# A change to a kernel

A Trainium2 kernel in raw Bass. Each change is traced through the code before it is run; then its result is given, and at the end why.

## The inputs

From the reference program:

~~~python
D_MODEL = 1024
BATCH = 1
SEQ = 512
DEPTH = 1
N_MEM = 256
MLA_HEADS = 8
QK_NOPE = 64
QK_ROPE = 32
V_HEAD = 64
Q_LORA = 384
KV_LORA = 256
MLA_WIDTH = MLA_HEADS * V_HEAD
SSM_WIDTH = 512
SSM_GROUP = 16
SSM_GROUPS = SSM_WIDTH // SSM_GROUP
SSM_STATE = 64
DT_MIN = 1e-3
DT_MAX = 1e-1
MIX_WIDTH = MLA_WIDTH + SSM_WIDTH
IN_WIDTH = Q_LORA + KV_LORA + QK_ROPE + SSM_WIDTH
X_HEADS = 4
X_HEAD_DIM = D_MODEL // X_HEADS
N_KEYS = 128
N_EXPERTS = N_KEYS * N_KEYS
PEER_HEADS = 8
PEER_TOPK = 16
D_KEY = 256
HALF_KEY = D_KEY // 2
Q_BLOCK = 128
TOK_BLOCK = 128
ROPE_THETA = 10000.0
LN_EPS = 1e-5
RMS_EPS = 1e-6
ALPHA = (2 * DEPTH) ** 0.25
BETA = (8 * DEPTH) ** -0.25
kernel_name = "hybrid_mla_s5_peer_deepnorm_layer"
~~~

The reference program's inputs, by name, type and shape:

~~~text
x: float32 [1, 512, 1024]
mem: float32 [1, 256, 1024]
positions: int32 [1, 512]
w_in: float32 [1, 1024, 1184]
g_cq: float32 [1, 384]
w_uq: float32 [1, 384, 768]
g_ckv: float32 [1, 256]
w_ukv: float32 [1, 256, 1024]
lam_re: float32 [1, 32, 64]
lam_im: float32 [1, 32, 64]
log_dt: float32 [1, 32]
b_re: float32 [1, 32, 64, 16]
b_im: float32 [1, 32, 64, 16]
c_re: float32 [1, 32, 16, 64]
c_im: float32 [1, 32, 16, 64]
d_skip: float32 [1, 32, 16]
w_glu: float32 [1, 512, 512]
b_glu: float32 [1, 512]
g_mla_out: float32 [1, 512]
g_ssm_out: float32 [1, 512]
w_out: float32 [1, 1024, 1024]
ln1_g: float32 [1, 1024]
ln1_b: float32 [1, 1024]
xq: float32 [1, 1024, 1024]
xk: float32 [1, 1024, 1024]
xv: float32 [1, 1024, 1024]
xo: float32 [1, 1024, 1024]
ln2_g: float32 [1, 1024]
ln2_b: float32 [1, 1024]
w_query: float32 [1, 1024, 2048]
sub_keys1: float32 [1, 128, 128]
sub_keys2: float32 [1, 128, 128]
u_tab: float32 [1, 16384, 1024]
v_tab: float32 [1, 16384, 1024]
ln3_g: float32 [1, 1024]
ln3_b: float32 [1, 1024]
~~~

## The kernel

This version passes the check below. Parts that the changes do not touch are left out, as marked.

~~~python
import math
from contextlib import ExitStack
import numpy as np
import concourse.bass as bass
from concourse import mybir
F32 = mybir.dt.float32
U32 = mybir.dt.uint32
I32 = mybir.dt.int32
ALU = mybir.AluOpType
ACT = mybir.ActivationFunctionType
AX = mybir.AxisListType
P = 128
D = 1024
T = 512
TC = 256
NC = T // TC
TB = TC // P
NTB = T // P
KD = D // P
M_MEM = 256
MB = M_MEM // P
H = 8
NOPE, ROPE, VH = 64, 32, 64
DQ = NOPE + ROPE
QL, KVL, SW = 384, 256, 512
XH = 4
G, NS, GC = 32, 64, 16
JT = G // 2
PH, NK, TOPK = 8, 128, 16
HK = PH * TOPK
ALPHA = 2.0 ** 0.25
MAGIC = 12582912.0
# ... lines 33 to 36 left out
PI_IN = 3.1415925
GELU_C = math.sqrt(2.0 / math.pi)
RB = 5
YBANK = 5
OB = 6
SLOTS = 4
SLOT = 2048
PW = 256
NSL = 8
DB = 4
CW = 6 * P + 32 + 16 + 1
def shape_constants():
# ... lines 49 to 60 left out
    c[0:32, 512:640] = np.tile(np.eye(32), (1, 4))
    c[0:32, 640:768] = np.tile(rot[0:32, 0:32], (1, 4))
# ... lines 63 to 67 left out
def bc(ap, axis, n):
    a = ap.unsqueeze(axis)
    shape = list(a.shape)
    shape[axis] = n
    return a.to_broadcast(shape)
# ... lines 73 to 123 left out
        for tb in range(TB):
            jobs += [(("ks", c, tb, g), "act") for g in range(4)]
    return jobs
JOBS = jobs_of_pe()
NUM = {name: n for n, (name, _) in enumerate(JOBS)}
EMPTIED = {}
# ... lines 130 to 150 left out
PIECES = weight_pieces()
PNUM = {p[0]: n for n, p in enumerate(PIECES)}
LANDED = {}
# ... lines 154 to 157 left out
def peer_items():
    out = [("u", 0, n) for n in range(HK // NSL)] + [("w", 0)]
    out += [("uv", 1, n) for n in range(2 * HK // NSL)] + [("w", 1), ("o", 0)]
    return out + [("v", 1, n) for n in range(HK // NSL)] + [("o", 1)]
# ... lines 162 to 180 left out
ITEMS = peer_items()
TICKS = chain_ticks()
LEFT_OVER = 6
def items_at_ticks():
    whole = sum(w for _, w in TICKS)
    n = len(ITEMS) - LEFT_OVER
    at, served, out = 0.0, 0, {}
    for key, w in TICKS:
        at += w
        upto = int(n * at / whole + 1e-6)
        out[key] = ITEMS[served:upto]
        served = upto
    return out, ITEMS[served:]
AT_TICK, LAST_ITEMS = items_at_ticks()
UNIT0 = {("u", 0): 0, ("uv", 1): 16, ("v", 1): 48, ("u", 2): 64, ("uv", 3): 80, ("v", 3): 112}
def build(nc, a, consts, out, stop=None):
    ctx = ExitStack()
    with ctx:
        def sb(name, cols, dt=F32, rows=P):
            return ctx.enter_context(nc.sbuf_tensor(name, [rows, cols], dt))
        def sem(name):
            return ctx.enter_context(nc.semaphore(name))
        ring = sb("weight_ring", SLOTS * SLOT)
        xcur_t = sb("xcur", NTB * D)
# ... lines 205 to 221 left out
        diag_t = sb("diag", 2 * DB * P)
        peer_t = sb("peer_small", 3 * 2 * HK + 3 * 2 * NSL)
# ... lines 224 to 228 left out
        ident = cst[:, 0:128]
# ... lines 230 to 237 left out
        xcur = xcur_t[:, :].rearrange("p (t d) -> p t d", t=NTB)
# ... lines 239 to 242 left out
        V = v_t[:, :].rearrange("p (t n) -> p t n", t=NTB)
# ... lines 244 to 246 left out
        BT = BT_t[:, :].rearrange("p (i c m) -> p i c m", i=2, c=4)
        CT = CT_t[:, :].rearrange("p (i j h) -> p i j h", i=2, j=JT)
# ... lines 249 to 265 left out
        PT = scratch[:, 3328:4352].rearrange("p (k t) -> p k t", k=NTB)
# ... lines 267 to 299 left out
        rowbuf = [rowbuf_t[:, D * s:D * (s + 1)] for s in range(NSL)]
        diag = diag_t[:, :].rearrange("p (q s m) -> p q s m", q=2, s=DB)
        hbuf = peer_t[:, 0:256].rearrange("p (q n) -> p q n", q=2)
        wbuf = peer_t[:, 256:512].rearrange("p (q n) -> p q n", q=2)
        gel = peer_t[:, 512:768].rearrange("p (q n) -> p q n", q=2)
        h8 = peer_t[:, 768:784].rearrange("p (q n) -> p q n", q=2)
        w8 = peer_t[:, 784:800].rearrange("p (q n) -> p q n", q=2)
# ... lines 307 to 316 left out
        psum = ctx.enter_context(nc.psum_tensor("banks", [P, 8, 512], F32))
        def bank_of(name):
            return psum[:, NUM[name] % RB, :]
# ... lines 320 to 332 left out
        dve_c = sem("dve_chain")
# ... lines 334 to 368 left out
        row_land = [sem("row_land%d" % i) for i in range(NSL)]
        u_done = sem("u_done")
        v_done = sem("v_done")
        stage_ok = sem("stage_ok")
        dots_ok = sem("dots_ok")
        w8_ok = sem("w8_ok")
        h_ok = sem("h_ok")
        h_act = sem("h_act")
        w_ok = sem("w_ok")
        diag_ok = sem("diag_ok")
        peer_out = sem("peer_out")
# ... lines 380 to 382 left out
        def wslot(name):
            n = PNUM[name]
            _, _, k, cols_, _ = PIECES[n]
            at = n % SLOTS * SLOT
            return ring[:, at:at + k * cols_].rearrange("p (k n) -> p k n", k=k)
        def wait_piece(eng, name):
            eng.wait_ge(w_land[PNUM[name] % SLOTS], LANDED[name])
            return wslot(name)
        def wait_emptied(eng, name):
            eng.wait_ge(emptied[JOBS[NUM[name]][1]], EMPTIED[name])
        def wait_job(eng, name):
            eng.wait_ge(pe_done, NUM[name] + 1)
        deep = {n: a[n][0].rearrange("(k p) n -> p k n", p=P) for n in ("w_in", "w_out", "w_query", "xq", "xk", "xv", "xo", "w_glu")}
        def piece_transfers(name):
# ... lines 397 to 409 left out
        def _(sp):
            def load_x(c):
                if c:
                    wait_job(sp, ("mem", 15))
                sp.dma_start(xcur[:, c * TB:(c + 1) * TB, :],
                             a["x"][0, c * TC:(c + 1) * TC, :].rearrange("(t p) d -> p t d", p=P)).then_inc(x_land, 16)
            def load_piece(n):
                name = PIECES[n][0]
                if n >= SLOTS:
                    wait_job(sp, PIECES[n - SLOTS][1])
                for dst, src in piece_transfers(name):
                    sp.dma_start(dst, src).then_inc(w_land[n % SLOTS], 16)
            sp.dma_start(cst[:, :], consts).then_inc(c_land, 16)
            sp.dma_start(rows[0:16, :], a["lam_re"][0].rearrange("(j g) q -> j (g q)", g=2)).then_inc(par_land, 16)
# ... lines 424 to 426 left out
            for name, n in (("g_ckv", 2), ("g_cq", 3), ("d_skip", 4), ("b_glu", 4), ("g_mla_out", 4), ("g_ssm_out", 4)):
                src = a[name][0].rearrange("g h -> (g h)") if name == "d_skip" else a[name][0]
                sp.dma_start(rows[at:at + n, :], src.rearrange("(c p) -> c p", p=P)).then_inc(par_land, 16)
                at += n
            load_x(0)
# ... lines 432 to 446 left out
            for tb in range(NTB):
                sp.wait_ge(fin_ok, tb + 1)
                sp.dma_start(out[0, tb * P:(tb + 1) * P, :], xcur[:, tb, :]).then_inc(out_land, 16)
            sp.wait_ge(out_land, 16 * NTB)
        def server(serve):
            left = [key for key, _ in TICKS]
            def tick(*key):
                if key in AT_TICK:
                    assert left.pop(0) == key, key
                    for item in AT_TICK[key]:
                        serve(*item)
            return tick
        @block.tensor
        def _(pe):
            order = iter(JOBS)
            def bank(name):
                assert next(order)[0] == name
                n = NUM[name]
                if n >= RB:
                    wait_emptied(pe, JOBS[n - RB][0])
                return psum[:, n % RB, :]
            def product(outp, pairs):
                for i, (l, r) in enumerate(pairs):
                    last = pe.matmul(outp, l, r, start=(i == 0), stop=(i == len(pairs) - 1))
                return last
            def add_rows(base, first, p, slots, i=0):
                for d, s in enumerate(slots):
                    pe.wait_ge(row_land[s], i * 16 + 16 * (base + 1))
                    row = rowbuf[s]
                    st = first and d == 0
                    pe.matmul(psum[:, OB, :], diag[:, p, d, :], row[:, 0:512], start=st, stop=False, skip_group_check=True)
                    pe.matmul(psum[:, OB + 1, :], diag[:, p, d, :], row[:, 512:D], start=st, stop=False,
                              skip_group_check=True).then_inc(v_done, 1)
            def serve_at(kind, tb, n, p, i=0):
                if kind not in ("uv", "v"):
                    return
                base = UNIT0[(kind, tb)] + n
                if kind == "uv":
                    if n == 0 and type(i) is int and tb > 1:
                        pe.wait_ge(peer_out, tb - 1)
                    pe.wait_ge(diag_ok, i + (HK * (tb - 1) // DB + n + 1))
                    add_rows(base, n == 0 and type(i) is int, p, (1, 3, 5, 7), i)
                elif kind == "v":
                    if n == 0 and type(i) is int:
                        pe.wait_ge(peer_out, tb)
                    for half in range(2):
                        pe.wait_ge(diag_ok, i * 2 + (HK * tb // DB + 2 * n + half + 1))
                        add_rows(base, n == 0 and type(i) is int and half == 0, half, range(4 * half, 4 * half + 4), i)
            def serve(kind, tb, n=0):
                serve_at(kind, tb, n, n % 2)
            tick = server(serve)
            def transposed(name, c, ready):
                for k in range(KD):
                    b = bank((name, c, k))
                    if k == 0:
                        ready()
                    for tb in range(TB):
                        last = pe.transpose(b[:, tb * P:(tb + 1) * P], xcur[:, c * TB + tb, k * P:(k + 1) * P], ident)
                    last.then_inc(pe_done, 1)
                    if k in (3, 7):
                        tick(name, c, k)
            def channels(name, w, j, act_in, depth):
                b = bank(name)
                product(b[:, 0:TC], [(w[:, k, j * P:(j + 1) * P], act_in(k)) for k in range(depth)]).then_inc(pe_done, 1)
            pe.wait_ge(c_land, 16)
            for c in range(NC):
                if c == 0:
                    pe.wait_ge(rows_ok, 1)
                    pe.transpose(bank(("cols",))[:, 0:69], rows[0:69, :], ident[0:69, 0:69]).then_inc(pe_done, 1)
                transposed("xT", c, lambda: pe.wait_ge(x_land, 16 * (c + 1)))
                if c == 0:
# ... lines 518 to 553 left out
                pe.matmul(b[:, 0:TC], rep, kraw[0:ROPE, :], start=True, stop=True)
                pe.matmul(b[:, TC:2 * TC], reprot, kraw[0:ROPE, :], start=True, stop=True).then_inc(pe_done, 1)
                if c == 0:
                    pe.wait_ge(bt_ok, 1)
# ... lines 558 to 593 left out
                def bu(j):
                    b = bank(("bu", c, j))
                    q, r = j // 4, j % 4
                    for i in range(2):
                        last = pe.matmul(b[:, i * TC:(i + 1) * TC], BT[32 * r:32 * r + 32, i, q, :],
                                         uT[32 * r:32 * r + 32, q, :], start=True, stop=True)
                    last.then_inc(pe_done, 1)
                def score(i):
                    h, qb = i // TB, i % TB
                    keys = (c * TB + qb + 1) * P
                    b = bank(("sc", c, i))
                    pe.matmul(b[:, 0:keys], qT[0:DQ, h, qb * P:(qb + 1) * P], kT[0:DQ, h, 0:keys],
                              start=True, stop=True).then_inc(pe_done, 1)
                def mem_kv(i):
                    b = bank(("mem", i))
                    w = wait_piece(pe, ("xk" if i < 8 else "xv", 0, i % 8 // 2))
                    if i < 8:
                        pairs = [(w[:, k, (i % 2) * P:(i % 2 + 1) * P], memT[:, k, :]) for k in range(KD)]
                    else:
                        pairs = [(memT[:, k, (i % 2) * P:(i % 2 + 1) * P], w[:, k, :]) for k in range(KD)]
                    product(b[:, 0:PW], pairs).then_inc(pe_done, 1)
# ... lines 615 to 631 left out
                def state_out(j):
                    q, r = j // 4, j % 4
                    yb = psum[:, YBANK, (q % 2) * TC:(q % 2 + 1) * TC]
                    pe.wait_ge(st_ok, c * JT + j + 1)
                    if r == 0 and 4 * c + q >= 1:
                        pe.wait_ge(y_ok, 4 * c + q)
                    product(yb[32 * r:32 * r + 32, :],
                            [(CT[:, i, j, :], sS[:, j % 2, i, :]) for i in range(2)]).then_inc(y_mm, 1)
# ... lines 640 to 691 left out
                def xscore(i):
                    h, tb = i // TB, i % TB
                    b = bank(("xs", c, i))
                    product(b[:, 0:M_MEM], [(qTx[:, 2 * h + dc, tb * P:(tb + 1) * P], kTx[:, 2 * h + dc, :]) for dc in range(2)]).then_inc(pe_done, 1)
                def xbehind(i):
                    b = bank(("xPT", c, i))
                    pe.wait_ge(xpn, c * XH * TB + i + 1)
                    for mb in range(MB):
                        last = pe.transpose(b[:, mb * P:(mb + 1) * P], Px[:, i % 2, mb * P:(mb + 1) * P], ident)
                    last.then_inc(pe_done, 1)
                    if i % TB == TB - 1:
                        h = i // TB
                        wait_emptied(pe, ("xPT", c, i))
                        for dc in range(2):
                            b = bank(("ox", c, h, dc))
                            product(b[:, 0:TC], [(vx[:, mb, (2 * h + dc) * P:(2 * h + dc + 1) * P], PTx[:, h % 2, mb, :]) for mb in range(MB)]).then_inc(pe_done, 1)
# ... lines 708 to 716 left out
                for n in range(4):
                    w = wait_piece(pe, ("xo", c, n))
                    for tb in range(TB):
                        b = bank(("xo", c, n, tb))
                        product(b[:, 0:PW], [(oTx[:, k, tb * P:(tb + 1) * P], w[:, k, :]) for k in range(KD)]).then_inc(pe_done, 1)
                    tick("xo", c, n)
                for tb in range(TB):
                    tick("ln2", c, tb)
                transposed("x2T", c, lambda: pe.wait_ge(ln_ok, 2 * TB * c + 2 * TB))
                wait_emptied(pe, ("x2T", c, KD - 1))
                for n in range(16):
                    if n % 2 == 0:
                        w = wait_piece(pe, ("wq", c, n // 2))
                    channels(("qq", c, n), w, n % 2, x_of, KD)
                    tick("qq", c, n)
                wait_emptied(pe, ("qq", c, 15))
                for tb in range(TB):
                    for g in range(4):
# ... lines 735 to 752 left out
        def _(act):
            chain = [0]
            def step(ins):
                ins.then_inc(act_c, 1)
                chain[0] += 1
                act.wait_ge(act_c, chain[0])
            order = iter([n for n, e in JOBS if e == "act"])
            def take(name, ops):
                assert next(order) == name, name
                wait_job(act, name)
                ops(bank_of(name)).then_inc(emptied["act"], 1)
            def take_exp(name, out_, scale, bias, total, signal, count):
                assert next(order) == name, name
                wait_job(act, name)
                b = bank_of(name)
                act.activation(out_, b[:, 0:out_.shape[1]], ACT.Exp, bias=bias, scale=scale, accum_out=total).then_inc(signal, 1)
                act.wait_ge(signal, count)
                act.sem_inc(emptied["act"], 1)
            def copy(dst, src):
                return act.copy(dst, src)
            devs = [0]
            def deviation():
                devs[0] += 1
                act.wait_ge(var_ok, devs[0])
                act.activation(std[:, 0:1], mv[:, 1:2], ACT.Sqrt, bias=kc[:, 1:2]).then_inc(std_ok, 1)
            loads = [0]
            def load_ln(g, b, after):
                if after:
                    act.wait_ge(ln_ok, after)
                act.dma_start(lngb[:, 0:D], a[g][0:1, :].to_broadcast([P, D])).then_inc(ln_land, 16)
                act.dma_start(lngb[:, D:2 * D], a[b][0:1, :].to_broadcast([P, D])).then_inc(ln_land, 16)
            def make_diag(batch, q, i, per, weights):
                if not isinstance(i, int) or batch >= 2:
                    act.wait_ge(v_done, i * (DB * per) + DB * (batch - 1))
                for d in range(DB):
                    last = act.mul(diag[:, q, d, :], ident, weights[:, d:d + 1])
                last.then_inc(diag_ok, 1)
            def serve(kind, tb, n=0):
                if kind == "w":
                    act.wait_ge(h_ok, tb + 1)
                    act.activation(gel[:, tb % 2, :], gel[:, tb % 2, :], ACT.Tanh, scale=GELU_C).then_inc(h_act, 1)
                elif kind == "uv":
                    if n == 0:
                        act.wait_ge(w_ok, tb)
                    make_diag(HK * (tb - 1) // DB + n, n % 2, 0, 1, wbuf[:, (tb - 1) % 2, DB * n:DB * (n + 1)])
                elif kind == "v":
                    if n == 0:
                        act.wait_ge(w_ok, tb + 1)
                    for half in range(2):
                        at = NSL * n + DB * half
                        make_diag(HK * tb // DB + 2 * n + half, half, 0, 2, wbuf[:, tb % 2, at:at + DB])
            staged = [0]
            def serve_loop(kind, tb, units):
                w0 = staged[0]
                wide, vt = (DB, tb - 1) if kind == "uv" else (NSL, tb)
                with act.Fori(1, units // 2) as m:
                    i = m * 2
                    for p in range(2):
                        act.copy(w8[:, p, 0:wide], wbuf[:, vt % 2, bass.ds(i * wide + wide * p, wide)]).then_inc(w8_ok, 1)
                        act.wait_ge(w8_ok, i + (w0 - 2 + p + 1))
                        for half in range(wide // DB):
                            q = p if kind == "uv" else half
                            make_diag(HK * vt // DB + wide // DB * p + half, q, i, wide // DB,
                                      w8[:, p, DB * half:DB * half + DB])
                staged[0] += units - 2
            tick = server(serve)
            load_ln("ln1_g", "ln1_b", 0)
# ... lines 820 to 827 left out
            step(act.activation(absr, red, ACT.Abs))
            act.activation(cosr, absr, ACT.Sin, scale=-1.0, bias=kc[:, 2:3]).then_inc(par_act, 1)
            act.wait_ge(par_dve, 4)
            f = ang[:, 0:512]
            act.activation(trig_t[:, 512:1024], f, ACT.Sin, scale=6.283185).then_inc(trig_ok, 1)
            step(act.activation(ang[:, 512:1024], f, ACT.Abs))
            act.activation(trig_t[:, 0:512], ang[:, 512:1024], ACT.Sin, scale=-6.283185, bias=kc[:, 2:3]).then_inc(trig_ok, 1)
            act.wait_ge(par_dve, 5)
            f = ang[:, 1024:1536]
            act.activation(ropeS, f, ACT.Sin).then_inc(trig_ok, 1)
            step(act.activation(ang[:, 1536:2048], f, ACT.Abs))
            act.activation(ropeC, ang[:, 1536:2048], ACT.Sin, scale=-1.0, bias=kc[:, 2:3]).then_inc(trig_ok, 1)
            for c in range(NC):
                tok = slice(c * TC, (c + 1) * TC)
                def transposed(name):
                    for k in range(KD):
                        take((name, c, k), lambda b: copy(actT[:, k, :], b[:, 0:TC]))
                        if k in (3, 7):
                            tick(name, c, k)
                if c:
                    wait_job(act, ("qq", c - 1, 15))
                transposed("xT")
                if c == 0:
# ... lines 851 to 863 left out
                    def ops(b):
                        act.activation(sq5[:, n, :], b[:, 0:TC], ACT.Square).then_inc(sq_ok, 1)
                        return copy(cT[:, n, :], b[:, 0:TC])
# ... lines 867 to 873 left out
                def ops(b):
                    act.activation(rms[:, 0:TC], b[:, 0:TC], ACT.Sqrt, scale=1.0 / KVL, bias=kc[:, 0:1])
                    return act.activation(rms[:, TC:2 * TC], b[:, TC:2 * TC], ACT.Sqrt, scale=1.0 / QL, bias=kc[:, 0:1])
# ... lines 877 to 882 left out
                    def ops(b):
                        copy(qT[0:NOPE, 2 * i, :], b[0:NOPE, 0:TC])
                        return copy(qT[0:NOPE, 2 * i + 1, :], b[NOPE:2 * NOPE, 0:TC])
# ... lines 886 to 888 left out
                    def ops(b):
                        copy(kT[0:NOPE, 2 * i, tok], b[0:NOPE, 0:TC])
                        return copy(kT[0:NOPE, 2 * i + 1, tok], b[NOPE:2 * NOPE, 0:TC])
# ... lines 892 to 896 left out
                def exps(i):
                    keys = (c * TB + i % TB + 1) * P
                    act.wait_ge(smax, c * JT + i + 1)
                    if i == 0:
                        act.wait_ge(q_ok, 2 * (c + 1))
                    if i >= 2:
                        wait_job(act, ("PT", c, i - 2))
                    take_exp(("sc", c, i), Pq[:, i % 2, 0:keys], DQ ** -0.5, nmax[:, i % 2:i % 2 + 1],
                             rsum[:, i % 2:i % 2 + 1], pexp, c * JT + i + 1)
# ... lines 906 to 930 left out
                act.wait_ge(gl_dve, 4 * c + 2)
                act.activation(g1, g1, ACT.Tanh, scale=GELU_C).then_inc(gl_act, 1)
                wait_emptied(act, ("pv", c, H - 1))
                wait_job(act, ("pv", c, H - 1))
# ... lines 935 to 943 left out
                act.wait_ge(gl_dve, 4 * c + 4)
                act.activation(g1, g2, ACT.Square, scale=0.5).then_inc(sqm, 1)
                for n in range(4):
                    last = act.mul(yT[:, n, :], g2[:, n * TC:(n + 1) * TC], kcol[:, 4 + n:5 + n])
# ... lines 948 to 960 left out
                def xexps(i):
                    act.wait_ge(xsmax, c * XH * TB + i + 1)
                    if i >= 2:
                        wait_job(act, ("xPT", c, i - 2))
                    take_exp(("xs", c, i), Px[:, i % 2, :], 1.0 / 16, nmax[:, 2 + i % 2:3 + i % 2],
                             rsum[:, 2 + i % 2:3 + i % 2], xexp, c * XH * TB + i + 1)
# ... lines 967 to 1014 left out
        def _(pool):
            chain = [0]
            def step(ins):
                ins.then_inc(pool_c, 1)
                chain[0] += 1
                pool.wait_ge(pool_c, chain[0])
            def gather(s, table, index):
                pool.indirect_dma_start(rowbuf[s], None, a[table][0], bass.IndirectOffsetOnAxis(index, 0)).then_inc(row_land[s], 16)
            def wait_buffer(kind, tb, n, s, i, dyn):
                d, v = pool.wait_ge, None
                if kind == "u":
                    if n == 0 and not dyn:
                        if tb:
                            pool.wait_ge(v_done, HK * tb - NSL + s + 1)
                    else:
                        pool.wait_ge(u_done, i * NSL + (HK * tb + NSL * (n - 1) + s + 1))
                elif kind == "uv":
                    if n == 0 and not dyn:
                        pool.wait_ge(u_done, HK * tb - NSL + s + 1)
                    elif s % 2 == 0:
                        pool.wait_ge(u_done, i * 4 + (HK * tb + 4 * (n - 1) + s // 2 + 1))
                    else:
                        pool.wait_ge(v_done, i * 4 + (HK * (tb - 1) + 4 * (n - 1) + s // 2 + 1))
                else:
                    if n == 0 and not dyn:
                        if s % 2 == 0:
                            pool.wait_ge(u_done, HK * (tb + 1) - 4 + s // 2 + 1)
                        else:
                            pool.wait_ge(v_done, HK * tb - 4 + s // 2 + 1)
                    else:
                        pool.wait_ge(v_done, i * NSL + (HK * tb + NSL * (n - 1) + s + 1))
            def serve(kind, tb, n=0):
                if kind in ("w", "o"):
                    return
                if n == 0 and kind != "v":
                    pool.wait_ge(route_ok, tb + 1)
                for s in range(NSL):
                    wait_buffer(kind, tb, n, s, 0, False)
                    if kind == "uv":
                        t_, hk = (tb, 4 * n + s // 2) if s % 2 == 0 else (tb - 1, 4 * n + s // 2)
                    else:
                        t_, hk = tb, NSL * n + s
                    table = "v_tab" if kind == "v" or (kind == "uv" and s % 2) else "u_tab"
                    gather(s, table, ids_t[:, t_ * HK + hk:t_ * HK + hk + 1])
            tick = server(serve)
            stages = [0]
            def serve_loop(kind, tb, units):
                base = stages[0]
                with pool.Fori(1, units // 2) as m:
                    i = m * 2
                    for p in range(2):
                        if kind == "uv":
                            st = idstage[:, p, :].rearrange("p (n e) -> p n e", e=2)
                            pool.tensor_copy(st[:, :, 0], ids_t[:, bass.ds(i * 4 + (tb * HK + 4 * p), 4)])
                            pool.tensor_copy(st[:, :, 1], ids_t[:, bass.ds(i * 4 + ((tb - 1) * HK + 4 * p), 4)]).then_inc(stage_ok, 1)
                        else:
                            pool.tensor_copy(idstage[:, p, :], ids_t[:, bass.ds(i * NSL + (tb * HK + NSL * p), NSL)]).then_inc(stage_ok, 1)
                        pool.wait_ge(stage_ok, i + (base - 2 + p + 1))
                        for s in range(NSL):
                            wait_buffer(kind, tb, p, s, i, True)
                            pool.nop(nofuse=True)
                            gather(s, "v_tab" if kind == "v" or (kind == "uv" and s % 2) else "u_tab", idstage[:, p, s:s + 1])
                stages[0] += units - 2
# ... lines 1078 to 1083 left out
            def scale_x(c, name):
                for k in (3, 7):
                    if k == 7:
                        wait_job(pool, (name, c, KD - 1))
                        for tb in range(TB):
                            pool.tensor_scalar(xcur[:, c * TB + tb, :], xcur[:, c * TB + tb, :], ALPHA, 0.0, ALU.mult, ALU.add).then_inc(xscaled, 1)
                    tick(name, c, k)
            for c in range(NC):
# ... lines 1092 to 1143 left out
        def _(dve):
            chain = [0]
            def mark(ins):
                ins.then_inc(dve_c, 1)
                chain[0] += 1
            def settle():
                dve.wait_ge(dve_c, chain[0])
            def step(ins):
                mark(ins)
                settle()
            order = iter([n for n, e in JOBS if e == "dve"])
            def open_job(name):
                assert next(order) == name, name
                wait_job(dve, name)
                return bank_of(name)
# ... lines 1159 to 1169 left out
                dve.wait_ge(ln_land, ln_value)
                step(dve.tensor_tensor(z, z, lngb[:, 0:D], ALU.mult))
                dve.tensor_tensor(z, z, lngb[:, D:2 * D], ALU.add).then_inc(signal, 1)
            def dot(s, tb, base, i, dst):
                dve.wait_ge(row_land[s], i * 16 + 16 * (base + 1))
                dve.tensor_tensor_reduce(out=rowbuf[s], in0=rowbuf[s], in1=xcur[:, tb, :], scale=1.0, scalar=0.0,
                                         op0=ALU.mult, op1=ALU.add, accum_out=dst).then_inc(u_done, 1)
            def serve(kind, tb, n=0):
                if kind == "w":
                    dve.wait_ge(u_done, HK * (tb + 1))
                    h_, g_, w_ = hbuf[:, tb % 2, :], gel[:, tb % 2, :], wbuf[:, tb % 2, :]
                    step(dve.tensor_tensor(g_, h_, h_, ALU.mult))
                    step(dve.tensor_scalar(g_, g_, 0.044715, 1.0, ALU.mult, ALU.add))
                    dve.tensor_tensor(g_, g_, h_, ALU.mult).then_inc(h_ok, 1)
                    step(dve.tensor_scalar(h_, h_, 0.5, None, ALU.mult))
                    dve.wait_ge(h_act, tb + 1)
                    step(dve.scalar_tensor_tensor(out=g_, in0=g_, scalar=1.0, in1=h_, op0=ALU.add, op1=ALU.mult))
                    dve.tensor_tensor(w_, g_, gates_t[:, tb * HK:(tb + 1) * HK], ALU.mult).then_inc(w_ok, 1)
                    return
                if kind == "o":
                    dve.wait_ge(v_done, HK * (tb + 1))
                    z2 = xcur[:, tb, :].rearrange("p (i n) -> p i n", i=2)
                    dve.scalar_tensor_tensor(out=z2, in0=z2, scalar=ALPHA, in1=psum[:, OB:OB + 2, :],
                                             op0=ALU.mult, op1=ALU.add).then_inc(peer_out, 1)
                    return
                base = UNIT0[(kind, tb)] + n
                if kind == "u":
                    for s in range(NSL):
                        hk = NSL * n + s
                        dot(s, tb, base, 0, hbuf[:, tb % 2, hk:hk + 1])
                elif kind == "uv":
                    for s in range(0, NSL, 2):
                        hk = 4 * n + s // 2
                        dot(s, tb, base, 0, hbuf[:, tb % 2, hk:hk + 1])
            tick = server(serve)
            stored = [0]
            def serve_loop(kind, tb, units):
                if kind == "v":
                    return
                s0, base = stored[0], UNIT0[(kind, tb)]
                n_dots = NSL if kind == "u" else 4
                with dve.Fori(1, units // 2) as m:
                    i = m * 2
                    for p in range(2):
                        for d in range(n_dots):
                            dot(d if kind == "u" else 2 * d, tb, base + p, i, h8[:, p, d:d + 1])
                        dve.wait_ge(u_done, i * n_dots + (HK * tb + n_dots * (p + 1)))
                        dve.tensor_copy(hbuf[:, tb % 2, bass.ds(i * n_dots + n_dots * p, n_dots)], h8[:, p, 0:n_dots]).then_inc(dots_ok, 1)
                        dve.wait_ge(dots_ok, i + (s0 - 2 + p + 1))
                stored[0] += units - 2
            li, dtl, dt, mag, cosr, sinr, absr, a1, red = par[1:10]
            lr = par[0]
            k_, th, t0, t1, nr, ni, den, fre, fim, rden, rt, rhi, rlo = par[10:23]
# ... lines 1223 to 1233 left out
            dve.tensor_tensor(a1, lr, dt, ALU.mult).then_inc(par_dve, 1)
            def reduce_angle(dst, src, kbuf):
                step(dve.tensor_scalar(kbuf, src, INV2PI, MAGIC, ALU.mult, ALU.add))
                step(dve.tensor_scalar(kbuf, kbuf, -MAGIC, None, ALU.add))
                step(dve.scalar_tensor_tensor(out=dst, in0=kbuf, scalar=-C1, in1=src, op0=ALU.mult, op1=ALU.add))
                step(dve.scalar_tensor_tensor(out=dst, in0=kbuf, scalar=-C2, in1=dst, op0=ALU.mult, op1=ALU.add))
                step(dve.scalar_tensor_tensor(out=dst, in0=kbuf, scalar=-C3, in1=dst, op0=ALU.mult, op1=ALU.add))
                return dve.tensor_scalar(dst, dst, PI_IN, -PI_IN, ALU.min, ALU.max)
# ... lines 1242 to 1338 left out
                def row_max(i):
                    keys = (c * TB + i % TB + 1) * P
                    wait_job(dve, ("sc", c, i))
                    if c or i:
                        dve.wait_ge(smax, c * JT + i)
                    b = bank_of(("sc", c, i))
                    step(dve.tensor_tensor(b[:, keys - P:keys], b[:, keys - P:keys], causal, ALU.add))
                    step(dve.tensor_reduce(gsum[:, 0:1], b[:, 0:keys], AX.X, ALU.max, negate=True))
                    dve.tensor_scalar(nmax[:, i % 2:i % 2 + 1], gsum[:, 0:1], DQ ** -0.5, None, ALU.mult).then_inc(smax, 1)
                def take_y(q):
                    dve.wait_ge(y_mm, c * JT + 4 * q + 4)
                    dve.scalar_tensor_tensor(out=yT[:, q, :], in0=uT[:, q, :], scalar=cols[:, 53 + q:54 + q],
                                             in1=psum[:, YBANK, (q % 2) * TC:(q % 2 + 1) * TC], op0=ALU.mult, op1=ALU.add).then_inc(y_ok, 1)
# ... lines 1352 to 1417 left out
                def xrow_max(i):
                    wait_job(dve, ("xs", c, i))
                    if c or i:
                        dve.wait_ge(xsmax, c * XH * TB + i)
                    b = bank_of(("xs", c, i))
                    step(dve.tensor_reduce(gsum[:, 2:3], b[:, 0:M_MEM], AX.X, ALU.max, negate=True))
                    dve.tensor_scalar(nmax[:, 2 + i % 2:3 + i % 2], gsum[:, 2:3], 1.0 / 16, None, ALU.mult).then_inc(xsmax, 1)
# ... lines 1425 to 1450 left out
                    def top16(vals, idx, n, s0, s1):
                        lo, hi = slice(16 * n, 16 * n + 8), slice(16 * n + 8, 16 * n + 16)
                        step(dve.max(vals[:, lo], s0))
                        mark(dve.max_index(idx[:, lo], vals[:, lo], s0))
                        step(dve.match_replace(s1, vals[:, lo], s0, -3e38))
                        step(dve.max(vals[:, hi], s1))
                        mark(dve.max_index(idx[:, hi], vals[:, hi], s1))
# ... lines 1458 to 1518 left out
NAMES = ["x", "mem", "positions", "w_in", "g_cq", "w_uq", "g_ckv", "w_ukv", "lam_re", "lam_im", "log_dt", "b_re", "b_im",
         "c_re", "c_im", "d_skip", "w_glu", "b_glu", "g_mla_out", "g_ssm_out", "w_out", "ln1_g", "ln1_b", "xq", "xk", "xv",
         "xo", "ln2_g", "ln2_b", "w_query", "sub_keys1", "sub_keys2", "u_tab", "v_tab", "ln3_g", "ln3_b"]
STOP = None
def kernel(**inputs):
# ... lines 1524 to 1527 left out
    for name in NAMES:
        arr = np.ascontiguousarray(inputs[name])
        arrays["in_" + name] = arr
        args[name] = nc.dram_tensor("in_" + name, arr.shape, mybir.dt.from_np(arr.dtype), kind="ExternalInput").ap()
    arrays["in_consts"] = shape_constants()
    consts = nc.dram_tensor("in_consts", (P, CW), F32, kind="ExternalInput").ap()
    out = nc.dram_tensor("out", (1, T, D), F32, kind="ExternalOutput").ap()
# ... lines 1535 to 1538 left out
~~~

## The check

Each version is built for the chip and then run in the instruction-level simulator with its race detector on. The run must end, and the outputs must be finite and agree with the reference within bounds. A version can fail by a data race, a semaphore race, a deadlock, NaN or inf, wrong values, a read of memory that it has not written, or a refusal by the build. The simulator fills memory that was never written with NaN and refuses most reads of bytes that still belong to an earlier tile.

## Change 1, to the kernel above

~~~diff
--- before.py
+++ after.py
@@ -192,7 +192,39 @@
         served = upto
     return out, ITEMS[served:]
 AT_TICK, LAST_ITEMS = items_at_ticks()
-UNIT0 = {("u", 0): 0, ("uv", 1): 16, ("v", 1): 48, ("u", 2): 64, ("uv", 3): 80, ("v", 3): 112}
+STAGE = {item: key[0] for key, items in AT_TICK.items() for item in items}
+RUNS = [("u", 0, 16), ("uv", 1, 32), ("v", 1, 16), ("u", 2, 16), ("uv", 3, 32), ("v", 3, 16)]
+UNITS = [(kind, tb, n) for kind, tb, units in RUNS for n in range(units)]
+UNIT_NO = {unit: i for i, unit in enumerate(UNITS)}
+V_SLOTS = {"u": (), "uv": (1, 3, 5, 7), "v": tuple(range(NSL))}
+FEW = {"proj": 1, "lat": 1, "glu": 1, "mix": 2, "ln1": 1, "x1T": 2, "qx": 2, "xu": 1, "xo": 1, "ln2": 1, "x2T": 2, "qq": 2}
+def vector_slots(kind, tb, n):
+    if kind == "v":
+        return (3, 7)
+    return V_SLOTS[kind][4 - FEW.get(STAGE.get((kind, tb, n)), 0):] if kind == "uv" else ()
+def rows_used():
+    count = {"u": 0, "v": 0, "x": 0}
+    used, after = {}, []
+    for unit in UNITS:
+        used[unit] = {}
+        v = 0
+        for s in range(NSL):
+            eng = "u" if s not in V_SLOTS[unit[0]] else "x" if s in vector_slots(*unit) else "v"
+            count[eng] += 1
+            used[unit][s] = (eng, count[eng])
+            v += s in V_SLOTS[unit[0]]
+            if eng != "u" and v % DB == 0:
+                after.append(count["v"])
+    return used, after
+USED, AFTER_BATCH = rows_used()
+def in_loop(unit, s, back):
+    kind, tb, n = unit
+    eng, at = USED[(kind, tb, 1)][s]
+    per = sum(e == eng for e, _ in USED[(kind, tb, 1)].values())
+    return eng, per, at + (n - 1 - back) * per
+def rows_of_block(tb, eng):
+    last = ("uv", tb + 1, 31) if tb % 2 == 0 else ("v", tb, 15)
+    return max((n for i in range(UNIT_NO[last] + 1) for e, n in USED[UNITS[i]].values() if e == eng), default=0)
 def build(nc, a, consts, out, stop=None):
     ctx = ExitStack()
     with ctx:
@@ -369,6 +401,8 @@
         row_land = [sem("row_land%d" % i) for i in range(NSL)]
         u_done = sem("u_done")
         v_done = sem("v_done")
+        x_done = sem("x_done")
+        used_sem = {"u": u_done, "v": v_done, "x": x_done}
         stage_ok = sem("stage_ok")
         dots_ok = sem("dots_ok")
         w8_ok = sem("w8_ok")
@@ -469,29 +503,27 @@
                 for i, (l, r) in enumerate(pairs):
                     last = pe.matmul(outp, l, r, start=(i == 0), stop=(i == len(pairs) - 1))
                 return last
-            def add_rows(base, first, p, slots, i=0):
-                for d, s in enumerate(slots):
-                    pe.wait_ge(row_land[s], i * 16 + 16 * (base + 1))
-                    row = rowbuf[s]
-                    st = first and d == 0
-                    pe.matmul(psum[:, OB, :], diag[:, p, d, :], row[:, 0:512], start=st, stop=False, skip_group_check=True)
-                    pe.matmul(psum[:, OB + 1, :], diag[:, p, d, :], row[:, 512:D], start=st, stop=False,
-                              skip_group_check=True).then_inc(v_done, 1)
             def serve_at(kind, tb, n, p, i=0):
                 if kind not in ("uv", "v"):
                     return
-                base = UNIT0[(kind, tb)] + n
-                if kind == "uv":
-                    if n == 0 and type(i) is int and tb > 1:
-                        pe.wait_ge(peer_out, tb - 1)
-                    pe.wait_ge(diag_ok, i + (HK * (tb - 1) // DB + n + 1))
-                    add_rows(base, n == 0 and type(i) is int, p, (1, 3, 5, 7), i)
-                elif kind == "v":
-                    if n == 0 and type(i) is int:
-                        pe.wait_ge(peer_out, tb)
-                    for half in range(2):
-                        pe.wait_ge(diag_ok, i * 2 + (HK * tb // DB + 2 * n + half + 1))
-                        add_rows(base, n == 0 and type(i) is int and half == 0, half, range(4 * half, 4 * half + 4), i)
+                first = n == 0 and type(i) is int
+                vt = tb - 1 if kind == "uv" else tb
+                unit = (kind, tb, n)
+                if first and vt:
+                    pe.wait_ge(peer_out, vt)
+                for m, s in enumerate(V_SLOTS[kind]):
+                    half = p if kind == "uv" else m // DB
+                    per = len(V_SLOTS[kind]) // DB
+                    if m % DB == 0:
+                        pe.wait_ge(diag_ok, i * per + (HK * vt // DB + per * n + m // DB + 1))
+                    if s in vector_slots(*unit):
+                        continue
+                    pe.wait_ge(row_land[s], i * 16 + 16 * (UNIT_NO[unit] + 1))
+                    row, d = rowbuf[s], diag[:, half, m % DB, :]
+                    st = first and m == 0
+                    pe.matmul(psum[:, OB, :], d, row[:, 0:512], start=st, stop=False, skip_group_check=True)
+                    pe.matmul(psum[:, OB + 1, :], d, row[:, 512:D], start=st, stop=False,
+                              skip_group_check=True).then_inc(v_done, 1)
             def serve(kind, tb, n=0):
                 serve_at(kind, tb, n, n % 2)
             tick = server(serve)
@@ -781,11 +813,19 @@
                     act.wait_ge(ln_ok, after)
                 act.dma_start(lngb[:, 0:D], a[g][0:1, :].to_broadcast([P, D])).then_inc(ln_land, 16)
                 act.dma_start(lngb[:, D:2 * D], a[b][0:1, :].to_broadcast([P, D])).then_inc(ln_land, 16)
-            def make_diag(batch, q, i, per, weights):
-                if not isinstance(i, int) or batch >= 2:
-                    act.wait_ge(v_done, i * (DB * per) + DB * (batch - 1))
+            def make_diag(unit, half, q, weights, i=0):
+                kind, tb, n = unit
+                vt = tb - 1 if kind == "uv" else tb
+                batches = len(V_SLOTS[kind]) // DB
+                batch = HK * vt // DB + batches * n + half
+                if type(i) is not int:
+                    per = AFTER_BATCH[batch + batches] - AFTER_BATCH[batch]
+                    act.wait_ge(v_done, i * per + (AFTER_BATCH[batch] - 2 // batches * per))
+                elif batch >= 2:
+                    act.wait_ge(v_done, AFTER_BATCH[batch - 2])
                 for d in range(DB):
-                    last = act.mul(diag[:, q, d, :], ident, weights[:, d:d + 1])
+                    if V_SLOTS[kind][DB * half + d] not in vector_slots(*unit):
+                        last = act.mul(diag[:, q, d, :], ident, weights[:, d:d + 1])
                 last.then_inc(diag_ok, 1)
             def serve(kind, tb, n=0):
                 if kind == "w":
@@ -794,13 +834,13 @@
                 elif kind == "uv":
                     if n == 0:
                         act.wait_ge(w_ok, tb)
-                    make_diag(HK * (tb - 1) // DB + n, n % 2, 0, 1, wbuf[:, (tb - 1) % 2, DB * n:DB * (n + 1)])
+                    make_diag((kind, tb, n), 0, n % 2, wbuf[:, (tb - 1) % 2, DB * n:DB * (n + 1)])
                 elif kind == "v":
                     if n == 0:
                         act.wait_ge(w_ok, tb + 1)
                     for half in range(2):
                         at = NSL * n + DB * half
-                        make_diag(HK * tb // DB + 2 * n + half, half, 0, 2, wbuf[:, tb % 2, at:at + DB])
+                        make_diag((kind, tb, n), half, half, wbuf[:, tb % 2, at:at + DB])
             staged = [0]
             def serve_loop(kind, tb, units):
                 w0 = staged[0]
@@ -808,12 +848,14 @@
                 with act.Fori(1, units // 2) as m:
                     i = m * 2
                     for p in range(2):
+                        for x in vector_slots(kind, tb, 1)[-1:]:
+                            _, per, at = in_loop((kind, tb, p), x, 2)
+                            act.wait_ge(x_done, i * per + at)
                         act.copy(w8[:, p, 0:wide], wbuf[:, vt % 2, bass.ds(i * wide + wide * p, wide)]).then_inc(w8_ok, 1)
                         act.wait_ge(w8_ok, i + (w0 - 2 + p + 1))
                         for half in range(wide // DB):
                             q = p if kind == "uv" else half
-                            make_diag(HK * vt // DB + wide // DB * p + half, q, i, wide // DB,
-                                      w8[:, p, DB * half:DB * half + DB])
+                            make_diag((kind, tb, p), half, q, w8[:, p, DB * half:DB * half + DB], i)
                 staged[0] += units - 2
             tick = server(serve)
             load_ln("ln1_g", "ln1_b", 0)
@@ -1020,36 +1062,20 @@
                 pool.wait_ge(pool_c, chain[0])
             def gather(s, table, index):
                 pool.indirect_dma_start(rowbuf[s], None, a[table][0], bass.IndirectOffsetOnAxis(index, 0)).then_inc(row_land[s], 16)
-            def wait_buffer(kind, tb, n, s, i, dyn):
-                d, v = pool.wait_ge, None
-                if kind == "u":
-                    if n == 0 and not dyn:
-                        if tb:
-                            pool.wait_ge(v_done, HK * tb - NSL + s + 1)
-                    else:
-                        pool.wait_ge(u_done, i * NSL + (HK * tb + NSL * (n - 1) + s + 1))
-                elif kind == "uv":
-                    if n == 0 and not dyn:
-                        pool.wait_ge(u_done, HK * tb - NSL + s + 1)
-                    elif s % 2 == 0:
-                        pool.wait_ge(u_done, i * 4 + (HK * tb + 4 * (n - 1) + s // 2 + 1))
-                    else:
-                        pool.wait_ge(v_done, i * 4 + (HK * (tb - 1) + 4 * (n - 1) + s // 2 + 1))
-                else:
-                    if n == 0 and not dyn:
-                        if s % 2 == 0:
-                            pool.wait_ge(u_done, HK * (tb + 1) - 4 + s // 2 + 1)
-                        else:
-                            pool.wait_ge(v_done, HK * tb - 4 + s // 2 + 1)
-                    else:
-                        pool.wait_ge(v_done, i * NSL + (HK * tb + NSL * (n - 1) + s + 1))
+            def wait_buffer(unit, s, i=0):
+                if type(i) is not int:
+                    eng, per, at = in_loop(unit, s, 1)
+                    pool.wait_ge(used_sem[eng], i * per + at)
+                elif UNIT_NO[unit]:
+                    eng, at = USED[UNITS[UNIT_NO[unit] - 1]][s]
+                    pool.wait_ge(used_sem[eng], at)
             def serve(kind, tb, n=0):
                 if kind in ("w", "o"):
                     return
                 if n == 0 and kind != "v":
                     pool.wait_ge(route_ok, tb + 1)
                 for s in range(NSL):
-                    wait_buffer(kind, tb, n, s, 0, False)
+                    wait_buffer((kind, tb, n), s)
                     if kind == "uv":
                         t_, hk = (tb, 4 * n + s // 2) if s % 2 == 0 else (tb - 1, 4 * n + s // 2)
                     else:
@@ -1071,7 +1097,7 @@
                             pool.tensor_copy(idstage[:, p, :], ids_t[:, bass.ds(i * NSL + (tb * HK + NSL * p), NSL)]).then_inc(stage_ok, 1)
                         pool.wait_ge(stage_ok, i + (base - 2 + p + 1))
                         for s in range(NSL):
-                            wait_buffer(kind, tb, p, s, i, True)
+                            wait_buffer((kind, tb, p), s, i)
                             pool.nop(nofuse=True)
                             gather(s, "v_tab" if kind == "v" or (kind == "uv" and s % 2) else "u_tab", idstage[:, p, s:s + 1])
                 stages[0] += units - 2
@@ -1170,13 +1196,25 @@
                 dve.wait_ge(ln_land, ln_value)
                 step(dve.tensor_tensor(z, z, lngb[:, 0:D], ALU.mult))
                 dve.tensor_tensor(z, z, lngb[:, D:2 * D], ALU.add).then_inc(signal, 1)
-            def dot(s, tb, base, i, dst):
-                dve.wait_ge(row_land[s], i * 16 + 16 * (base + 1))
-                dve.tensor_tensor_reduce(out=rowbuf[s], in0=rowbuf[s], in1=xcur[:, tb, :], scale=1.0, scalar=0.0,
+            def dot(unit, s, dst, i=0):
+                dve.wait_ge(row_land[s], i * 16 + 16 * (UNIT_NO[unit] + 1))
+                dve.tensor_tensor_reduce(out=rowbuf[s], in0=rowbuf[s], in1=xcur[:, unit[1], :], scale=1.0, scalar=0.0,
                                          op0=ALU.mult, op1=ALU.add, accum_out=dst).then_inc(u_done, 1)
+            def add_row(unit, s, weight, i=0):
+                kind, tb, n = unit
+                z = xcur[:, tb - 1 if kind == "uv" else tb, :]
+                dve.wait_ge(row_land[s], i * 16 + 16 * (UNIT_NO[unit] + 1))
+                if type(i) is not int:
+                    _, per, at = in_loop(unit, s, 0)
+                    dve.wait_ge(x_done, i * per + (at - 1))
+                elif USED[unit][s][1] > 1:
+                    dve.wait_ge(x_done, USED[unit][s][1] - 1)
+                dve.scalar_tensor_tensor(out=z, in0=rowbuf[s], scalar=weight, in1=z, op0=ALU.mult, op1=ALU.add).then_inc(x_done, 1)
             def serve(kind, tb, n=0):
                 if kind == "w":
                     dve.wait_ge(u_done, HK * (tb + 1))
+                    z = xcur[:, tb, :]
+                    mark(dve.tensor_scalar(z, z, ALPHA, None, ALU.mult))
                     h_, g_, w_ = hbuf[:, tb % 2, :], gel[:, tb % 2, :], wbuf[:, tb % 2, :]
                     step(dve.tensor_tensor(g_, h_, h_, ALU.mult))
                     step(dve.tensor_scalar(g_, g_, 0.044715, 1.0, ALU.mult, ALU.add))
@@ -1187,36 +1225,45 @@
                     dve.tensor_tensor(w_, g_, gates_t[:, tb * HK:(tb + 1) * HK], ALU.mult).then_inc(w_ok, 1)
                     return
                 if kind == "o":
-                    dve.wait_ge(v_done, HK * (tb + 1))
+                    dve.wait_ge(v_done, rows_of_block(tb, "v"))
+                    if rows_of_block(tb, "x"):
+                        dve.wait_ge(x_done, rows_of_block(tb, "x"))
                     z2 = xcur[:, tb, :].rearrange("p (i n) -> p i n", i=2)
-                    dve.scalar_tensor_tensor(out=z2, in0=z2, scalar=ALPHA, in1=psum[:, OB:OB + 2, :],
-                                             op0=ALU.mult, op1=ALU.add).then_inc(peer_out, 1)
+                    dve.tensor_tensor(z2, z2, psum[:, OB:OB + 2, :], ALU.add).then_inc(peer_out, 1)
                     return
-                base = UNIT0[(kind, tb)] + n
-                if kind == "u":
-                    for s in range(NSL):
-                        hk = NSL * n + s
-                        dot(s, tb, base, 0, hbuf[:, tb % 2, hk:hk + 1])
-                elif kind == "uv":
-                    for s in range(0, NSL, 2):
-                        hk = 4 * n + s // 2
-                        dot(s, tb, base, 0, hbuf[:, tb % 2, hk:hk + 1])
+                for s in range(NSL):
+                    if s in vector_slots(kind, tb, n):
+                        vt, hk = (tb - 1, 4 * n + s // 2) if kind == "uv" else (tb, NSL * n + s)
+                        add_row((kind, tb, n), s, wbuf[:, vt % 2, hk:hk + 1])
+                    elif s not in V_SLOTS[kind]:
+                        hk = NSL * n + s if kind == "u" else 4 * n + s // 2
+                        dot((kind, tb, n), s, hbuf[:, tb % 2, hk:hk + 1])
             tick = server(serve)
-            stored = [0]
+            stored, staged = [0], [0]
             def serve_loop(kind, tb, units):
-                if kind == "v":
-                    return
-                s0, base = stored[0], UNIT0[(kind, tb)]
-                n_dots = NSL if kind == "u" else 4
+                s0, w0 = stored[0], staged[0]
+                n_dots = NSL - len(V_SLOTS[kind])
                 with dve.Fori(1, units // 2) as m:
                     i = m * 2
                     for p in range(2):
-                        for d in range(n_dots):
-                            dot(d if kind == "u" else 2 * d, tb, base + p, i, h8[:, p, d:d + 1])
-                        dve.wait_ge(u_done, i * n_dots + (HK * tb + n_dots * (p + 1)))
-                        dve.tensor_copy(hbuf[:, tb % 2, bass.ds(i * n_dots + n_dots * p, n_dots)], h8[:, p, 0:n_dots]).then_inc(dots_ok, 1)
-                        dve.wait_ge(dots_ok, i + (s0 - 2 + p + 1))
-                stored[0] += units - 2
+                        unit = (kind, tb, p)
+                        if vector_slots(*unit):
+                            dve.wait_ge(w8_ok, i + (w0 - 2 + p + 1))
+                        for s in range(NSL):
+                            if s in vector_slots(*unit):
+                                at = V_SLOTS[kind].index(s)
+                                add_row(unit, s, w8[:, p, at:at + 1], i)
+                            elif s not in V_SLOTS[kind]:
+                                d = s if kind == "u" else s // 2
+                                dot(unit, s, h8[:, p, d:d + 1], i)
+                        if n_dots:
+                            dve.wait_ge(u_done, i * n_dots + (HK * tb + n_dots * (p + 1)))
+                            dve.tensor_copy(hbuf[:, tb % 2, bass.ds(i * n_dots + n_dots * p, n_dots)], h8[:, p, 0:n_dots]).then_inc(dots_ok, 1)
+                            dve.wait_ge(dots_ok, i + (s0 - 2 + p + 1))
+                if kind != "v":
+                    stored[0] += units - 2
+                if kind != "u":
+                    staged[0] += units - 2
             li, dtl, dt, mag, cosr, sinr, absr, a1, red = par[1:10]
             lr = par[0]
             k_, th, t0, t1, nr, ni, den, fre, fim, rden, rt, rhi, rlo = par[10:23]
~~~

### Trace

1. The hunks, in order.
- `UNIT0` goes. `STAGE`, `RUNS`, `UNITS`, `UNIT_NO`, `V_SLOTS`, `FEW`, `vector_slots`, `rows_used`, `in_loop` and `rows_of_block` come.
- A semaphore `x_done` and a table `used_sem` are added.
- PE `serve_at` skips the vector slots.
- ACT `make_diag` skips their diagonals and waits by `AFTER_BATCH`; its loop waits on `x_done` before it rewrites `w8`.
- Pool `wait_buffer` takes its counts from `USED`.
- DVE gains `add_row`, which reads `rowbuf`, `wbuf` or `w8`, and `xcur`. "w" pre-scales `xcur` by ALPHA; "o" becomes a plain add with banks 6 and 7; the loop adds rows.

2. Tables. `STAGE` holds items of blocks 0 and 1 only, so `vector_slots("uv", 3, n)` is `V_SLOTS["uv"][4:]` = (). "v" always gives (3, 7). For ("uv",1,n), a FEW of 1 gives (7,) and 2 gives (5,7). `UNIT_NO` at each run's start is 0, 16, 48, 64, 80, 112, equal to the old `UNIT0`. `AFTER_BATCH` gains one entry per "uv" unit and two per "v" unit, so its indices run 0–31, 32–63, 64–95, 96–127, matching `HK * vt // DB + batches * n + half`.

3. Do the diagonals stay safe? Static batch b waits `v_done` at `AFTER_BATCH[b-2]`, the last user of the same half. In the loop of ("v",3), per = 6; at i=2, p=0, half=0 the value is 12 + AFTER_BATCH[96] - 6, which is AFTER_BATCH[98], the entry for unit 1 half 0. Unit 2 half 0 is batch 100, so b-2 = 98. For "uv", i*4 + AFTER_BATCH[64+p] - 8 gives b-2 as well. Slots 0 and 4 for "v" and slot 1 for "uv" are never skipped, so `last` is bound and PE's `start` matmul exists.

4. Pool waits. Static: unit k waits for the use of the slot in unit k-1. Loop, ("v",3), slot 3, i=2, p=0: in_loop with back 1 gives 2*2 + at(1) - 4 = at(1), the use in unit 1, and the gather is for unit 2. The last trip, i=14, p=1, gives 28 + at(1) - 2 = at(14), for unit 15. `row_land` targets equal the old ones. Each of u, v and x has one incrementing engine, so no wait can be met by another stream.

5. The `w8` reuse. ACT waits `x_done` for slot 7 of unit i+p-2 before overwriting `w8[:, p]`. DVE waits `w8_ok` at i + (w0 - 1 + p) with w0 = 30 for ("v",3), because its `staged` adds 30 after "uv". ACT uses the same number. This closes, provided the unprinted callers run both loops over the same kinds.

6. `xcur` hazards. "w" first waits `u_done >= HK * (tb + 1)`, so every dot on that block is done before the scale. The scale is marked, and the next `step` settles the whole chain, so the first `add_row` sees it. Later adds wait `x_done` at count-1; in the loop, i*2 + (at - 1). "o" waits for `rows_of_block(tb, "x")` when it is nonzero. ALPHA*x plus all rows is the same sum as before. Weight indices: slot 7 of "uv" is 4n+3, its place in the diagonals; "v" slots 3 and 7 are 8n+3 and 8n+7.

7. Operands. "o" has one PSUM input and one SBUF input, within the one-PSUM-input limit. `add_row` has two SBUF tensors from partition 0 and a [P,1] fp32 scalar, the form `take_y` already uses.

8. Can DVE stall on a row held by PE? Slot 7 of unit n needs slot 7 of unit n-1 to be consumed. The old pool queue already put the gather of slot 6 behind PE's slot 5 of unit n-1, so dots already leaned on PE's previous unit. For "v" the lean is new, and PE's needs (`diag_ok`, `peer_out`) come from earlier items. The positions of some ticks are left out; no cycle is visible in the printed ones.

9. Who writes the new scalar `wbuf[:, vt % 2, hk:hk + 1]` before the static `add_row` reads it? DVE does, in "w": `dve.tensor_tensor(w_, g_, gates_t[...], ALU.mult).then_inc(w_ok, 1)`, a bare instruction without `step` or `mark`. Formerly only ACT read `wbuf`, behind `act.wait_ge(w_ok, tb + 1)`. `add_row` waits `row_land[s]` and `x_done`, never `w_ok`. The Trainium skill, on VectorE, says that DRAIN does not make a same-engine read-after-write safe, a [P,1] scalar operand being its measured case, and that such a dependency should have a semaphore. It also measures that one intervening DVE op removed the stale read; that is a timing observation, not an ordering edge.

10. Does another chain order it? Take ("w",1), ("o",0), ("v",1,0).
- "o" waits `v_done` and `x_done` for block 0, whose rows use `w_ok` = 1 only. Its own increment, `peer_out`, is not awaited by DVE in the printed serve.
- In ("v",1,0), slots 0 to 2 issue nothing on DVE. Slot 3 waits `row_land[3]` >= 16*49. That gather waits for slot 3 of ("uv",1,31); Pool's earlier gathers wait for that unit's slots 0 to 2. None follows the second `w_ok`.
- `x_done` at count-1 was reached by an add before "w".

No printed edge joins the write of `wbuf[:, 1, :]` to the read at hk = 3. The same shape returns at ("w",3) to ("v",3,0).

11. Could the main chain settle between them? The three items are 49, 50 and 51 of 62, about 80 percent through the ticks. A `step` between two ticks would close this site, since a later DVE completion would be awaited. The weights in `chain_ticks` are left out. FEW names "x2T" and "qq" for "uv" units; x2T banks are emptied by ACT, leaving little for DVE to settle on there. For ("uv",1,n) with n >= 1, slot 7 is ordered through w_ok, diag_ok, v_done and the next gather, so only first units are exposed.

12. Weighing. Counts, slots, diagonals and arithmetic close. The open place is the [P,1] weight that DVE writes and then reads with no wait on `w_ok`, at two sites on printed lines, either of which an unprinted settle might cover. The forecast is a data race on `wbuf` between "w" and the first `add_row` of a "v" run.

Verdict before the run: it fails with a data race (chance of passing: 27 in 100).

### Result

The version failed with a data race.

~~~text
RaceCondition: Single-core race (core 0)
READ(peer_small) without proper synchronization with prior op WRITE(peer_small) which is DVE instruction #2529, but this READ is only synchronized with DVE instructions through #2528.
Prior Instruction I-11216 : DVE TensorTensor wait:S[dve_chain]>=1134 out=[dt.float32@peer_small_set+384:[[816, 128], [1, 128]]] in=[dt.float32@peer_small_set+640:[[816, 128], [1, 128]], dt.float32@gates_set+384:[[512, 128], [1, 128]]] op=AluOpType.mult  update:S[w_ok]++1
Current Instruction I-11219 : DVE TensorScalarPtr wait:S[x_done]>=64 out=[dt.float32@xcur_set+3072:[[4096, 128], [1, 1024]]] in=[dt.float32@expert_rows_set+3072:[[8192, 128], [1, 1024]], dt.float32@peer_small_set+387:[[816, 128], [1, 1]], dt.float32@xcur_set+3072:[[4096, 128], [1, 1024]]] op0=AluOpType.mult reverse0=False op1=AluOpType.add reverse1=False apply_transpose=False is_tensor_scalar_addr=False is_scalar_tensor_tensor=True is_tensor_tensor_scan=False negate_second_output=False  update:S[x_done]++1
~~~

## Trying a fix

Steps 9 and 10 found this fault. The message's write at peer_small+384 is `wbuf[:, 1, :]` in ("w",3); its read at +387 is hk = 3, slot 3, of ("v",3,0). The wait x_done >= 64 predates that write. Every static `add_row` needs `w_ok` at vt + 1.

~~~diff
--- before.py
+++ after.py
@@ -1235,4 +1235,5 @@
                     if s in vector_slots(kind, tb, n):
                         vt, hk = (tb - 1, 4 * n + s // 2) if kind == "uv" else (tb, NSL * n + s)
+                        dve.wait_ge(w_ok, vt + 1)
                         add_row((kind, tb, n), s, wbuf[:, vt % 2, hk:hk + 1])
                     elif s not in V_SLOTS[kind]:
~~~

DVE increments `w_ok` once per "w", so vt + 1 is reached by an earlier instruction of its own queue, and no later increment can pass the wait. It covers blocks 0, 1 and 3. Loop adds read `w8` behind `w8_ok`. No deadlock is visible. The remaining risk is the ("v",3) loop and the last "o", which the stopped run may not have reached; their printed counts close, but their callers are left out. Chance of passing: 85 in 100.

The patched version passed the check.

The run confirms the cause and that nothing else in the simulated run failed; it was not run on a chip. The patch cures the fault, and every added row stays on DVE. "Every static `add_row` needs `w_ok`" is too wide: after a run's first unit, a gather already carries that order through ACT's `w_ok` wait, `diag_ok` and `v_done`. The forecast says that the loop callers are left out.

## Why change 1 failed

The deciding rule comes from the message and from the Trainium skill's VectorE page: program order and DRAIN do not secure a same-engine read-after-write. Before the change only ACT read `wbuf`, behind `act.wait_ge(w_ok, ...)`.

Harm on a chip is possible. The page measures stale [P,1] scalars in consecutive operations, and none after one intervening DVE operation; here no DVE operation stands between the write and the read.

The trace in hindsight. Steps 9 and 10 decided it, and they hold. Step 10 worked the block 1 site and named the block 3 site, where the run stopped, as the same shape.

One detail is false and decided nothing: step 7 calls two SBUF tensors with a [P,1] scalar the form `take_y` already uses, but `take_y` has its in1 in PSUM. Step 12 counts two sites and omits a possible third, ("w",0) to ("uv",1,0): if the left-out tick weights give that unit a vector slot, its `add_row` reads `wbuf[:, 0, :]` with no printed edge from "w" either, and the patch covers it. Step 11 rested on the left-out `chain_ticks`. The result does not say whether a settle covered block 1, though a first report at block 3 suggests that one likely did. Step 5 leaned on unprinted callers and step 8 on unprinted tick positions; the patched version, which differs by one wait line, supports both for the simulator.

To carry over. When work moves onto the engine that produces its operand, check that its read is ordered after the producing instruction: on VectorE, a read of what an earlier VectorE instruction wrote, a [P,1] scalar included, needs a semaphore wait or an explicit drain. That order may come directly or through a chain of waits that this engine joins before the read. Another engine's wait on the semaphore does not help unless such a chain leads back from it.
